# A change to a kernel

A Trainium2 kernel in raw Bass. Each change is traced through the code before it is run; then its result is given, and at the end why.

## The inputs

From the reference program:

~~~python
D_MODEL = 1024
BATCH = 1
SEQ = 512
DEPTH = 1
CTX_LEN = 256
GRID_W = 64
EXPAND = 2
D_INNER = EXPAND * D_MODEL
D_FOURIER = D_INNER // 4
FOURIER_GROUP = 64
N_FOURIER_GROUPS = D_FOURIER // FOURIER_GROUP
D_SSD = D_INNER - D_FOURIER
SSD_HEAD_DIM = 64
N_SSD_HEADS = D_SSD // SSD_HEAD_DIM
N_BC_GROUPS = 4
HEADS_PER_GROUP = N_SSD_HEADS // N_BC_GROUPS
D_STATE = 128
CONV_K = 3
CONV_CH = D_SSD + 2 * N_BC_GROUPS * D_STATE
CHUNK = 128
D_PROJ = 2 * D_FOURIER + D_SSD + CONV_CH + 2 * N_SSD_HEADS
PROJ_SPLITS = (D_FOURIER, 2 * D_FOURIER, 2 * D_FOURIER + D_SSD, 2 * D_FOURIER + D_SSD + CONV_CH)
EPS = 1e-6
DEPTH_2 = 2
HEAD_DIM = 64
HG_HEADS = 4
HG_WIDTH = HG_HEADS * HEAD_DIM
HG_CHUNK = 64
ATT_HEADS = 8
ATT_KV_HEADS = 2
ATT_WIDTH = ATT_HEADS * HEAD_DIM
ATT_KV_WIDTH = ATT_KV_HEADS * HEAD_DIM
WINDOW = 128
ROPE_THETA = 10000.0
SG_GROUPS = 4
SG_WIDTH = SG_GROUPS * HEAD_DIM
SG_CHUNK = 128
MIX_WIDTH = HG_WIDTH + ATT_WIDTH + SG_WIDTH
D_FF = 2816
N_NORMS = 8
def setup_inputs(seed=0):
    out = dict(first_inputs(seed))
    for name, value in second_inputs(seed + 1).items():
        if name != "x":
            out[name + "_2"] = value
    return out
def setup_inputs(seed=0):
    import zlib
    import numpy as np
    out = dict(_drawn_inputs(seed))
    spreads = {}
    factors = {'ctx': 8.0,
     'c_ctx': 8.0,
     'conv_b': 4.689,
     'd_skip': 4.04,
     'ssd_norm_w': 2.971,
     'b_fourier': 24.215,
     'attn_sinks_2': 8.0,
     'sg_ln_gain_2': 3.16,
     'hgrn_norm_gain_2': 3.584}
    for name, (base, spread) in spreads.items():
        noise = np.random.default_rng([zlib.crc32(name.encode()), seed]).standard_normal(out[name].shape)
        drawn = base * np.exp(spread * noise) if base else spread * noise
        out[name] = __import__('jax').numpy.asarray(drawn.astype(out[name].dtype))
    for name, factor in factors.items():
        out[name] = (out[name] * factor).astype(out[name].dtype)
    return out
~~~

## The kernel

This version passes the check below. Parts that the changes do not touch are left out, as marked.

~~~python
from contextlib import ExitStack
import numpy as np
import concourse.bass as bass
from concourse import mybir
F32 = mybir.dt.float32
F32R = mybir.dt.float32r
I32 = mybir.dt.int32
U8 = mybir.dt.uint8
ALU = mybir.AluOpType
ACT = mybir.ActivationFunctionType
AX = mybir.AxisListType
P = 128
SEQ = 512
CTX = 256
HALF = SEQ // 2
D = 1024
KT = D // P
EPS = 1e-6
SLOTS = 3
ADA_SLOTS = 7
ADA_SPLIT = 4
TURNED = 7
# ... lines 23 to 26 left out
UNIT = 8
DEPTH = 2
# ... lines 29 to 44 left out
ADA_T = 3 * KT
# ... lines 46 to 57 left out
for _layer in range(DEPTH):
    STREAM += [(("gu", _layer, 0), 2 * FT, KT), (("down", _layer, 0), KT, FT),
               (("in2", _layer), IN_T, KT), (("out2", _layer), KT, KT),
# ... lines 61 to 70 stand in the diff
        first[name], tile[name] = block, tiles
        block += n * k
        tiles += n
# ... lines 74 to 76 left out
    bank, earlier, last, ring = [], [], {}, 0
# ... lines 78 to 103 left out
    def done(self, name, *keys, bank_of=None):
        s = self.sem(name)
        self.n[name] += 1
        for key in keys:
            assert (name, key) not in self.values, (name, key)
            self.values[name, key] = self.n[name]
        if bank_of is not None:
            self.freed[bank_of] = (name, self.n[name])
        return s, 1
    def after(self, name, key):
        if self.counted is None:
            return self.sem(name), 1
        return self.sem(name), self.counted[0][name, key]
# ... lines 117 to 121 left out
LEVELS = [1, 2, 4, 8, 16, 32, 64]
C_ID, C_ONE, C_BLK, C_ROT, C_TRI, C_BELOW = range(0, 6 * P, P)
# ... lines 124 to 127 left out
C_COLS = C_LOW + 1
def fixed_tables():
    p, f = np.arange(P)[:, None], np.arange(P)[None, :]
    table = np.zeros((P, C_COLS), np.float32)
# ... lines 132 to 148 left out
    part = 2 * np.pi * np.outer(c, c) / 64
# ... lines 150 to 154 left out
    dft_c = blocks.reshape(P, 2 * P).astype(np.float32)
# ... lines 156 to 162 left out
P1_FIN, P1_C, P1_D, P1_DTB = P1_BF + 4, P1_BF + 12, P1_BF + 28, P1_BF + 52
P1_COLS = P1_DTB + 2
def build(nc, a, out, counted, stages):
    first_block, first_tile, units = stream_plan(stages)
    acc_of, earlier = accumulators(stages)
    ctx = ExitStack()
    with ctx:
        ev = Events(nc, ctx, counted)
        done, after, bank_free = ev.done, ev.after, ev.bank_free
        base = -(-nc.sbuf_base // 32) * 32
        def at(name, offset, shape, dt=F32):
            return nc.alloc_sbuf_tensor_at(name, [P, *shape], dt, offset=base + offset)
        def loads(*names):
            return {n: ctx.enter_context(nc.semaphore(f"loaded_{n}")) for n in names}
        KB = 1024
# ... lines 178 to 184 left out
        CONST = 96 * KB
        DYN = CONST + 15 * KB
        table = at("table", CONST, [C_COLS])
        masks = at("masks", CONST + 5 * KB, [len(LEVELS) + 1, P], U8)
# ... lines 189 to 192 left out
        masks_f = at("masks_f", DYN + 28 * KB, [len(LEVELS) + 1, P])
        par2 = at("par2", CONST + 6 * KB, [DEPTH, P2_COLS])
# ... lines 195 to 201 left out
        SM = DYN + 94 * KB
# ... lines 203 to 235 left out
        x_scaled = at("x_scaled", DYN, [KT, SEQ])
# ... lines 237 to 247 left out
        dft_c = at("dft_c", CONST + 10 * KB, [2 * P])
# ... lines 249 to 273 left out
        par1 = at("par1", SM, [P1_COLS])
        mod = at("mod", SM + 1216, [ADA_T, 2])
# ... lines 276 to 280 left out
        ada_raw = [at(f"ada_raw{i}", o, [UNIT, P]) for i, o in
                   enumerate((36 * KB, 40 * KB, 44 * KB, DYN + 72 * KB, DYN + 76 * KB, DYN + 36 * KB, DYN + 88 * KB))]
# ... lines 283 to 292 stand in the diff
        ple_lo = at("ple_lo", DYN + 24 * KB, [PLE_T, SEQ], F32R)
        diagonal = [at(f"diagonal{i}", DYN + 92 * KB + KB * i, [2, P]) for i in range(2)]
        ident = table[:, C_ID:C_ID + P]
        ones = table[:, C_ONE:C_ONE + P]
        blk64 = table[:, C_BLK:C_BLK + P]
        rot = table[:, C_ROT:C_ROT + P]
        banks = ctx.enter_context(nc.psum_tensor("banks", [P, 8, SEQ], F32))
        bank = [banks[:, i] for i in range(8)]
        acc = bank
        norm_bank = bank[4]
        mix_bank = bank[5:]
        rot_bank = [bank[i] for i in (2, 7, 4, 7, 6)]
        turn_bank = [norm_bank, mix_bank[2]]
        inv_post = banks[:, 4:6, 0:HALF]
        y_normed = banks[:, 4:6, HALF:SEQ]
        mod_bank = [bank[i] for i in (0, 1, 2, 3, 6, 7)]
        ctx_bank = [norm_bank, mix_bank[0]]
        raw_loaded = [ctx.enter_context(nc.semaphore(f"raw_loaded{i}")) for i in range(SLOTS)]
        ada_landed = [ctx.enter_context(nc.semaphore(f"ada_loaded{i}")) for i in range(ADA_SLOTS)]
        unit_split = ctx.enter_context(nc.semaphore("unit_split"))
        ld = loads("par1", "ctx", "dft_c", "dft_t", "x_again", "table", "masks", "par2", "pos", "h", *[f"mix{i}" for i in range(DEPTH)],
# ... lines 314 to 316 left out
        def ada_loaded(u):
            return ada_landed[u % ADA_SLOTS], 16 * (u // ADA_SLOTS + 1)
        def unit_loaded(u):
            return raw_loaded[u % SLOTS], 16 * ((u - WHOLE_UNITS) // SLOTS + 1)
        split_units = units - WHOLE_UNITS
# ... lines 322 to 326 left out
        def _(sp):
            for u in range(WHOLE_UNITS):
                if u in (12, 16):
# ... lines 330 to 337 stand in the diff
                    sp.dma_start(raw[:, i], a["stream"][r * SLOTS + (WHOLE_UNITS + i)]).then_inc(raw_loaded[i], 16)
            for k in range(0, KT, 2):
                sp.wait_ge(*after("h_new", ("last", k + 1)))
                sp.dma_start(out[:, k:k + 2], h[:, k:k + 2]).then_inc(stored, 16)
            sp.wait_ge(stored, 16 * (KT // 2))
        @block.gpsimd
        def _(pool):
            unit_high = ev.sem("unit_high")
            split = [WHOLE_UNITS]
            def low_part(i):
                for s in (slice(n, n + 2) for n in range(0, UNIT, 2)):
                    piece = pool.tensor_tensor(wlo[:, i, s], raw[:, i, s], whi[:, i, s].bitcast(F32), ALU.subtract)
                return piece
            def low_parts(upto):
                while split[0] < upto:
                    u = split[0]
                    pool.wait_ge(unit_high, u + 1 - WHOLE_UNITS)
# ... lines 355 to 416 left out
        def _(act):
            cast, last_copy = [WHOLE_UNITS], []
            def high_parts(upto):
                while cast[0] < min(upto, units):
                    u = cast[0]
                    act.wait_ge(*unit_loaded(u))
                    if u >= WHOLE_UNITS + SLOTS:
                        act.wait_ge(*after("product", ("unit", u - SLOTS)))
                    act.activation(whi[:, u % SLOTS], raw[:, u % SLOTS], ACT.Copy)\
                        .then_inc(*done("unit_high", ("unit", u)))
                    cast[0] += 1
# ... lines 428 to 533 left out
            def attention(layer):
# ... lines 535 to 548 left out
                def turned(i):
# ... lines 550 to 586 left out
            def first_block_act():
                act.dma_start(par1[:, :], a["par1"]).then_inc(ld["par1"], 16)
                act.dma_start(h[:, :, :], a["x"].rearrange("p (k t) -> p k t", t=SEQ)).then_inc(ld["h"], 16)
                act.dma_start(ctx_raw[:, :, :], a["ctx"].rearrange("p (k t) -> p k t", t=CTX)).then_inc(ld["ctx"], 16)
                act.dma_start(table[:, :], a["table"]).then_inc(ld["table"], 16)
                act.wait_ge(ld["par1"], 16)
                act.activation(c_silu[:, :, :], par1[:, P1_C:P1_C + 2 * KT].rearrange("p (k c) -> p k c", c=2), ACT.Silu)\
                    .then_inc(*done("c_silu", 0))
                act.wait_ge(*after("c_silu", 0))
                act.activation(c_parts[:, :, 0:2], c_silu[:, :, :], ACT.Copy).then_inc(*done("c_silu", "high"))
                log_and_exp()
                def ada_high(u):
                    act.wait_ge(*ada_loaded(u))
                    if u in ADA_BEFORE:
                        act.wait_ge(*after("product", ("unit", ADA_BEFORE[u])))
                    act.activation(ada_hi[:, ADA_SLOT[u]], ada_raw[u % ADA_SLOTS][:, :, :], ACT.Copy).then_inc(*done("ada_high", u))
                def rows_out(n):
                    act.wait_ge(*after("product", ("ada", n)))
                    if n < 4:
# ... lines 606 to 617 stand in the diff
                    act.activation(xhi[:, k], x_scaled[:, k], ACT.Copy).then_inc(*done("in_high", (k, 0)))
                    act.wait_ge(*after("in_scaled", (k, 1)))
                    act.activation(ctx_hi[:, k], ctx_scaled[:, k], ACT.Copy).then_inc(*done("in_high", (k, 1)))
                ada_high(0)
                ada_high(1)
# ... lines 623 to 647 stand in the diff
                modulated(3)
                high_parts(WHOLE_UNITS + 2)
# ... lines 650 to 656 stand in the diff
                        lower_bounds()
                    if m >= ZF0:
# ... lines 659 to 661 left out
                    if m == DT0:
                        act.activation(dt_raw[:, 0:SEQ], acc[acc_of[t]][:], ACT.Identity, bias=par1[:, P1_DTB:P1_DTB + 1])\
                            .then_inc(*done("dt_raw", 0, bank_of=t))
                        act.activation(dt_raw[:, SEQ:], ctx_bank[0][:, 0:CTX], ACT.Identity,
                                       bias=par1[:, P1_DTB:P1_DTB + 1]).then_inc(*done("dt_raw", 1))
                    elif U0 <= m < ZF0:
                        act.activation(u_in[:, m - U0], acc[acc_of[t]][:], ACT.Copy).then_inc(*done("u", m - U0, bank_of=t))
                    elif m >= ZF0:
                        act.activation(zf[:, m - ZF0], acc[acc_of[t]][:], ACT.Silu).then_inc(*done("zf", m - ZF0, bank_of=t))
# ... lines 671 to 674 left out
                    if m == U0:
                        act.wait_ge(*after("conv_out", C0 + 3))
                        act.dma_start(dft_t[:, :, :], a["dft_t"].rearrange("p (i t) -> p i t", t=SEQ)).then_inc(ld["dft_t"], 16)
# ... lines 678 to 691 left out
                for b in range(DT_ROWS // 16):
                    for e in range(2):
                        act.dma_start(bias_pieces[e::2, b], dt[3][16 * b:16 * b + 16, 0:SEQ].rearrange("r (i f) -> r i f", f=P))\
                            .then_inc(ld["masks"], 16)
                for n in range(2 * GROUPS):
                    g, d = divmod(n, 2)
                    if n == 6:
                        act.wait_ge(ld["masks"], 16 * (1 + 2 * (DT_ROWS // 16)))
# ... lines 700 to 813 left out
            def mix1_high_part(t):
                act.wait_ge(*after("mix1", t))
                if t == 0:
                    act.wait_ge(*after("product", ("in1b", ST - 1)))
# ... lines 818 to 836 left out
            def token_steps():
# ... lines 838 to 844 left out
                act.activation(y_decay[:, :, 0], y[:, :, 0:HEADS], ACT.Copy)
                act.activation(y_decay[:, :, 1], y[:, ::-1, HEADS:DT_ROWS], ACT.Copy)
# ... lines 847 to 856 stand in the diff
            def turn_angles():
                act.wait_ge(*after("prepared", "angles"))
# ... lines 859 to 861 left out
            for layer in range(DEPTH):
                for s in range(4):
                    q = (layer, s)
                    if s == 3:
                        act.dma_start(ple_raw[:, :, :], a["ple"][layer].rearrange("p (k t) -> p k t", t=SEQ))\
                            .then_inc(ld[f"ple{layer}"], 16)
                    norm_in(q, par2[:, layer, P2_NORM + 16 * s:P2_NORM + 16 * s + KT])
                    high_parts(units_to(q) + SLOTS + 3)
                    inverse_root((("pre", q), D, norm_bank[:], inv_rms[:]))
                    high_parts(units_to(q) + SLOTS + 4)
                    if s in (0, 2):
                        gu = ("gu", layer, s // 2)
                        for j in range(FT):
                            tile_ready(gu, 2 * j + 1, KT)
                            act.wait_ge(*after("gate_scaled", (q, j)))
                            act.activation(tmp[0][:], tmp[0][:], ACT.Silu).then_inc(*done("silu", (q, j)))
                            act.wait_ge(*after("act_formed", (q, j)))
                            act.activation(act_hi[:, j], tmp[1][:], ACT.Copy).then_inc(*done("act_high", (q, j)))
                            if j == 0:
                                high_parts(units_to(q) + SLOTS + 5)
                        y_out(("down", layer, s // 2), q, FT, y_over_x)
                    elif s == 1:
                        act.dma_start(mixpar[:, :], a["mixpar"][layer]).then_inc(ld[f"mix{layer}"], 16)
# ... lines 885 to 933 left out
        def _(v):
# ... lines 935 to 1153 left out
            def prepare():
# ... lines 1155 to 1157 left out
                v.wait_ge(ld["par2"], 16)
# ... lines 1159 to 1177 left out
                v.tensor_tensor(small[:, 14:16], small[:, 16:18], small[:, 8:10], ALU.subtract).then_inc(*done("prepared", "lb"))
# ... lines 1179 to 1186 left out
            def prepare_angles():
                ready = lambda key: v.wait_ge(*after("prepared", key))
                v.wait_ge(ld["table"], 16)
                v.wait_ge(ld["pos"], 16)
                v.tensor_copy(turns[:], pos[:].bitcast(I32)).then_inc(*done("prepared", "pos"))
                ready("pos")
                v.tensor_scalar(angle[:], turns[:], table[:, C_INV:C_INV + 1], None, ALU.mult)\
# ... lines 1194 to 1199 left out
                for name, dst, turn in (("cos", cos_t, 0.25), ("sin", sin_t, 0.0)):
# ... lines 1201 to 1215 left out
                    ready((name, 6))
                    v.tensor_scalar(dst[:], dst[:], -3.1415925, None, ALU.max)\
                        .then_inc(*done("prepared", (name, 7), *(["angles"] if name == "sin" else [])))
            def first_block_dve():
                v.wait_ge(*after("c_silu", "high"))
                v.tensor_tensor(c_parts[:, :, 2:4], c_silu[:, :, :], c_parts[:, :, 0:2].bitcast(F32), ALU.subtract)\
                    .then_inc(*done("start_step", ("c_low", 0)))
                def ada_low(u):
                    v.wait_ge(*after("ada_high", u))
                    if u in ADA_BEFORE:
                        v.wait_ge(*after("product", ("unit", ADA_BEFORE[u])))
                    v.tensor_tensor(ada_lo[:, ADA_SLOT[u]], ada_raw[u % ADA_SLOTS][:, :, :], ada_hi[:, ADA_SLOT[u]].bitcast(F32),
                                    ALU.subtract).then_inc(*done("ada_low", u))
# ... lines 1229 to 1237 left out
                def normed(key, dst, src, inverse):
                    n, t = src.shape[1:]
                    v.tensor_tensor(dst, src, inverse.unsqueeze(1).broadcast_to([P, n, t]), ALU.mult)\
                        .then_inc(*done("start_step", ("x_normed", key)))
                def modulation_half(e):
# ... lines 1243 to 1256 stand in the diff
                def in_low(k):
                    for c, (src, hi, lo) in enumerate(((x_scaled, xhi, xlo), (ctx_scaled, ctx_hi, ctx_lo))):
                        v.wait_ge(*after("in_high", (k, c)))
                        v.tensor_tensor(lo[:, k], src[:, k], hi[:, k].bitcast(F32), ALU.subtract).then_inc(*done("in_low", (k, c)))
                ada_low(0)
                ada_low(1)
# ... lines 1263 to 1298 stand in the diff
                    ctx_modulated(k)
                in_low(KT - 2)
# ... lines 1301 to 1306 stand in the diff
                    if m == B0 + 2:
                        v.wait_ge(*after("mod_turned", "gate"))
                        v.tensor_tensor(mod[:, 2 * KT:], bank[6][:, 0:2 * KT].rearrange("p (m c) -> p m c", c=2),
                                        par1[:, P1_ADA + 2 * KT:P1_ADA + ADA_T].unsqueeze(2).broadcast_to([P, KT, 2]), ALU.add)\
                            .then_inc(*done("start_step", ("mod", "gate")))
# ... lines 1312 to 1330 left out
                for m in range(FT4):
                    t = first_tile["four"] + m
                    v.wait_ge(*after("product", ("four", m)))
                    v.scalar_tensor_tensor(zf[:, m], acc[acc_of[t]][:], par1[:, P1_BF + m:P1_BF + m + 1], zf[:, m],
# ... lines 1335 to 1366 left out
                v.wait_ge(ld["x_again"], 16)
# ... lines 1368 to 1469 left out
            def own_scale(g):
# ... lines 1471 to 1473 left out
                v.tensor_tensor(cbd, cbt[g % 2][:, :, :],
                                ident.unsqueeze(1).broadcast_to([P, 4, P]), ALU.mult).then_inc(*done("cb_diag", (g, 0)))
# ... lines 1476 to 1523 left out
            def mix1_low_part(t):
                v.wait_ge(*after("mix1_high", t))
                v.tensor_tensor(mix1_lo(t), mix1(t), mix1_hi(t).bitcast(F32), ALU.subtract)\
# ... lines 1527 to 1532 left out
            def norm_tile(t):
                if t % 3 == 0:
                    v.wait_ge(*after("inverse", ("ssd", t // 3)))
                v.scalar_tensor_tensor(zs[:, t], zs[:, t], par1[:, P1_SSD + t:P1_SSD + t + 1], tmp[0][:],
                                       ALU.mult, ALU.mult).then_inc(*done("mix1", FT4 + t))
            v.memset(small[:, 0:1], EPS).then_inc(*done("eps", 0))
            first_block_dve()
            def gains(layer, n):
                return par2[:, layer, P2_NORM + 8 * n:P2_NORM + 8 * n + 8]
            before = None
            for layer in range(DEPTH):
                for s in range(4):
                    q = (layer, s)
                    if before is None:
                        boundary("first", None, q, par1[:, P1_FIN:P1_FIN + KT], gains(layer, 2 * s))
# ... lines 1548 to 1553 left out
                    if s in (0, 2):
                        gu = ("gu", layer, s // 2)
                        for j in range(FT):
                            t = first_tile[gu] + 2 * j
                            v.wait_ge(*after("product", (gu, 2 * j)))
                            v.tensor_tensor(tmp[0][:], acc[acc_of[t]][:], inv_rms[:], ALU.mult)\
                                .then_inc(*done("gate_scaled", (q, j), bank_of=t))
                            v.wait_ge(*after("product", (gu, 2 * j + 1)))
# ... lines 1562 to 1572 left out
                    elif s == 1:
                        def projected(m):
                            t = first_tile["in2", layer] + m
                            v.wait_ge(*after("product", (("in2", layer), m)))
# ... lines 1577 to 1631 left out
        def _(pe):
            def product(stage, tiles, k_tiles, hi, lo, source, key, after_first=None, leading=False, after_tile=None):
# ... lines 1634 to 1636 left out
                for ms, k in order:
                    x_h, x_l = (hi[:, k], lo[:, k]) if hi is not None else (mix1_hi(k), mix1_lo(k))
                    if leading and k == 0 and ms[0] == 0:
                        for e in range(2):
                            s = slice(e * HALF, e * HALF + HALF)
                            for m in ms:
                                t = first_tile[stage] + m
                                if e == 0 and earlier[t] is not None:
                                    pe.wait_ge(*(bank_free(earlier[t]) or (ev.sem("product"), 1)))
# ... lines 1646 to 1652 left out
                                pe.matmul(acc[acc_of[t]][:, s], whi[:, u % SLOTS, i], x_h[:, s], start=(e == 0), stop=False,
                                          skip_group_check=True)
                                pe.matmul(acc[acc_of[t]][:, s], wlo[:, u % SLOTS, i], x_h[:, s], start=False, stop=False,
                                          skip_group_check=True)
# ... lines 1657 to 1659 left out
                            pe.wait_ge(*(bank_free(earlier[t]) or (ev.sem("product"), 1)))
# ... lines 1661 to 1670 left out
                    for m in ms:
# ... lines 1672 to 1675 left out
                        mm = pe.matmul(acc[acc_of[t]][:], whi[:, u % SLOTS, i], x_l, start=False, stop=(k == k_tiles - 1),
                                       skip_group_check=leading and m < leads)
# ... lines 1678 to 1784 left out
            def attention(layer):
# ... lines 1786 to 1819 left out
                def values(i):
# ... lines 1821 to 1832 left out
                    mm.then_inc(*done("att_o", (layer, "part", i), *([(layer, t)] if n == 3 else [])))
# ... lines 1834 to 1847 left out
            def gating_step(layer, m):
                if m == 12:
                    pe.wait_ge(*after("sg_act", ("gelu", layer)))
                    for g in range(2):
                        mm = pe.matmul(acc[2][:], ones, z[:, 10 + g], start=(g == 0), stop=(g == 1))
# ... lines 1853 to 1870 left out
            def first_block_pe():
                pe.wait_ge(*after("start_step", ("c_low", 0)))
                def modulation(u):
                    n, k = divmod(2 * u, KT)
                    if u in ADA_SLOT:
                        pe.wait_ge(*after("ada_low", u))
                        for part in (ada_hi, ada_lo):
                            for i in range(2):
                                mm = pe.matmul(mod_bank[n][0:4, :], c_parts[:, k + i], part[:, ADA_SLOT[u], 4 * i:4 * i + 4],
                                               start=(k == 0 and i == 0 and part is ada_hi),
                                               stop=(k == KT - 2 and i == 1 and part is ada_lo), skip_group_check=True)
                    else:
                        pe.wait_ge(*ada_loaded(u))
                        for i in range(2):
                            mm = pe.matmul(mod_bank[n][0:2, :], c_silu[:, k + i], ada_raw[u % ADA_SLOTS][:, 4 * i:4 * i + 4],
                                           start=False, stop=(k == KT - 2 and i == 1), skip_group_check=True)
                    mm.then_inc(*done("product", ("unit", u), *([("ada", n)] if k == KT - 2 else [])))
                def gate_rows_part(n, ks):
                    for k in ks:
                        u = (n * KT + k) // 2
                        if k % 2 == 0:
                            pe.wait_ge(*ada_loaded(u))
                        mm = pe.matmul(mod_bank[n][0:2, :], c_silu[:, k], ada_raw[u % ADA_SLOTS][:, k % 2 * 4:k % 2 * 4 + 4],
                                       start=(k == 0), stop=(k == KT - 1))
                        if k % 2:
# ... lines 1896 to 1934 stand in the diff
                for j in range(FT4):
                    wave_tokens(j)
# ... lines 1937 to 1943 left out
                product("four", FT4, FT4, four_hi, four_lo, "four", lambda k: k,
# ... lines 1945 to 1948 left out
            def rest_of_out():
                for m in range(OUT1_LEADS, KT):
# ... lines 1951 to 1953 left out
                    for k in range(MIX_T):
                        u, i = place("out1", m, k, MIX_T, OUT1_LEADS)
                        if i == 0:
                            pe.wait_ge(unit_split, u + 1 - WHOLE_UNITS)
# ... lines 1958 to 1961 left out
                        keys = [("unit", u)] * (i == UNIT - 1) + [("out1", m)] * (k == MIX_T - 1)
                        if keys:
                            mm.then_inc(*done("product", *keys))
            def context_states(m):
                for n in (2 * m, 2 * m + 1):
                    g = n // 2
                    pe.wait_ge(*after("ctx_weighted", n))
                    pe.wait_ge(*(after("h0", n - 4) if n >= 4 else after("four_formed", n)))
                    for i in range(2):
# ... lines 1971 to 1977 stand in the diff
                        dst, cdst = acc[acc_of[first_tile["in1a"] + m]][:], ctx_bank[m][:, 0:CTX]
                        if i == 0:
                            pe.wait_ge(unit_split, u + 1 - WHOLE_UNITS)
                        if m == 0:
                            pe.wait_ge(*after("in_low", (k, 1)))
                        w_h, w_l = whi[:, u % SLOTS, i], wlo[:, u % SLOTS, i]
                        first, last = k == 0, k == KT - 1
                        pe.matmul(dst, w_h, xhi[:, k], start=first, stop=False)
                        pe.matmul(dst, w_h, xlo[:, k], start=False, stop=False)
                        pe.matmul(cdst, w_h, ctx_hi[:, k], start=first, stop=False)
                        pe.matmul(cdst, w_h, ctx_lo[:, k], start=False, stop=False)
                        pe.matmul(cdst, w_l, ctx_hi[:, k], start=False, stop=last)
                        mm = pe.matmul(dst, w_l, xhi[:, k], start=False, stop=last)
# ... lines 1991 to 1998 stand in the diff
                if counted and earlier[t] >= ADA_T:
                    pe.wait_ge(*bank_free(earlier[t]))
                if with_ctx and m >= 2:
                    pe.wait_ge(*(after("dt_raw", 1) if m == 2 else after("conv", m - 2)))
                pe.wait_ge(unit_split, u + 1 - WHOLE_UNITS)
# ... lines 2004 to 2013 left out
                mm.then_inc(*done("product", ("unit", u), (stage, m)))
            def turn_conv(m):
                pe.wait_ge(*after("conv_out", m))
                pe.wait_ge(*(after("conv_tok", m - 1) if m > B0 else after("start_step", ("mod", "gate"))))
                buf = conv[m % 2]
                turn(mix_bank[1], buf if m >= XS0 else b_x[:, m - B0])
                for i in range(2):
                    mm = pe.transpose(mix_bank[2][:, i * P:(i + 1) * P], buf[:, SEQ + i * P:SEQ + (i + 1) * P], ident)
                mm.then_inc(*done("conv_turned", m))
            def wave_tokens(j):
                if j == 0:
                    pe.wait_ge(ld["dft_c"], 16)
# ... lines 2026 to 2033 left out
            def wave(j):
                if j == 0:
                    pe.wait_ge(ld["dft_t"], 16)
# ... lines 2037 to 2039 left out
                for c, cols in enumerate((slice(0, HALF + 1), slice(HALF + 1, SEQ))):
                    for i in range(4):
                        mm = pe.matmul(bank[4 + j][:, cols], four_tok[:, j, i, c], dft_t[:, i, cols], start=(i == 0), stop=(i == 3),
                                       skip_group_check=True)
# ... lines 2044 to 2296 left out
~~~

## The check

Each version is built for the chip and then run in the instruction-level simulator with its race detector on. The run must end, and the outputs must be finite and agree with the reference within bounds. A version can fail by a data race, a semaphore race, a deadlock, NaN or inf, wrong values, a read of memory that it has not written, or a refusal by the build. The simulator fills memory that was never written with NaN and refuses most reads of bytes that still belong to an earlier tile. The race detector takes semaphore waits and drains, with what follows from them, as order. Queue order serves between TensorE's matmuls and transposes, except in the row-tile case below; on another engine it does not order a compute instruction's write after an earlier compute instruction's read, whatever the distance. It also counts as data races, when nothing orders them, two engines on one PSUM bank and 32-partition quadrant, reads included; two matmuls from different row tiles of one tiling mode into one bank and quadrant; and two Pool instructions in which different Q7 cores both read or both write the same 16 partitions, the cores being counted from each operand's start partition. A wait on an engine's compute instruction covers its earlier compute instructions. Most reads of SBUF or PSUM bytes last written under another tensor's name are refused, padding included.

## Change 1, to the kernel above

~~~diff
--- before.py
+++ after.py
@@ -61,10 +61,10 @@
                (("gu", _layer, 1), 2 * FT, KT), (("down", _layer, 1), KT, FT),
                (("gate", _layer), KT, KT), (("proj", _layer), KT, PLE_T)]
 WHOLE_UNITS = ADA_T * KT // UNIT
+GATE_UNITS = 4
 ADA_UNITS = WHOLE_UNITS * 2 // 3
-ADA_WHOLE = (3, 5, 7, 9, 11, 13)
-ADA_SLOT = {0: 0, 1: 1, 2: 2, 4: 3, 6: 0, 8: 1, 10: 2, 12: 3, 14: 2, 15: 3}
-ADA_BEFORE = {6: 0, 8: 1, 10: 2, 12: 4, 14: 10, 15: 12}
+ADA_SLOT = {0: 0, 1: 1, 3: 2, 4: 3, 6: 0, 8: 1, 9: 0, 10: 1, 12: 2, 14: 3, 15: 2}
+ADA_BEFORE = {6: 0, 8: 1, 9: 6, 10: 8, 12: 3, 14: 4, 15: 12}
 def stream_plan(stages):
     first, tile, block, tiles = {}, {}, 0, 0
     for name, n, k in stages:
@@ -283,10 +283,10 @@
         ada_hi = at("ada_hi", 48 * KB, [ADA_SPLIT, UNIT, P], F32R)
         ada_lo = at("ada_lo", 64 * KB, [ADA_SPLIT, UNIT, P], F32R)
         mod_rows = at("mod_rows", DYN + 40 * KB, [D * 2])
-        gate_rows = at("gate_rows", DYN + 32 * KB, [D])
+        gate_rows = at("gate_rows", DYN + 32 * KB, [SEQ])
+        gate_sum = at("gate_sum", DYN + 34 * KB, [SEQ])
         c_silu = at("c_silu", DYN + 24 * KB, [KT, 2])
         c_parts = at("c_parts", DYN + 24 * KB + 64, [KT, 4], F32R)
-        join = at("join", DYN + 24 * KB + 192, [2])
         ctx_total = at("ctx_total", DYN + 27 * KB, [CTX])
         ple_raw = at("ple_raw", DYN + 16 * KB, [PLE_T, SEQ])
         ple_hi = at("ple_hi", DYN + 20 * KB, [PLE_T, SEQ], F32R)
@@ -330,8 +330,13 @@
                     for i in ((0,) if u == 12 else (1, 2)):
                         sp.dma_start(raw[:, i], a["stream"][WHOLE_UNITS + i]).then_inc(raw_loaded[i], 16)
                 if u >= ADA_SLOTS:
-                    sp.wait_ge(*(after("ada_low", u - ADA_SLOTS) if u - ADA_SLOTS in ADA_SLOT else after("product", ("unit", u - ADA_SLOTS))))
+                    sp.wait_ge(*(after("ada_low", u - ADA_SLOTS) if u - ADA_SLOTS in ADA_SLOT else
+                                 after("product", ("unit", u - ADA_SLOTS)) if u - ADA_SLOTS < ADA_UNITS else after("gate_added", (u - ADA_SLOTS, 1))))
                 sp.dma_start(ada_raw[u % ADA_SLOTS][:, :, :], a["stream"][u]).then_inc(ada_landed[u % ADA_SLOTS], 16)
+                if u == 20:
+                    sp.dma_start(dft_c[:, :], a["dft_c"]).then_inc(ld["dft_c"], 16)
+                    sp.dma_start(masks_f[:, :, :], a["masks"].rearrange("p (l f) -> p l f", f=P)).then_inc(ld["masks"], 16)
+                    sp.dma_start(par2[:, :, :], a["par2"].rearrange("l p c -> p l c")).then_inc(ld["par2"], 16)
             with sp.Fori(1, split_units // SLOTS) as r:
                 for i in range(SLOTS):
                     sp.wait_ge(unit_split, r * SLOTS + (i + 1 - SLOTS))
@@ -606,12 +611,13 @@
                         act.activation(mod_rows[0:4, n * SEQ:(n + 1) * SEQ], mod_bank[n][0:4, :], ACT.Copy)\
                             .then_inc(*done("mod_rows", n))
                     else:
-                        act.activation(gate_rows[0:2, (n - 4) * SEQ:(n - 3) * SEQ], mod_bank[n][0:2, :], ACT.Copy)\
+                        act.activation(gate_rows[0:2, :], mod_bank[n][0:2, :], ACT.Copy)\
                             .then_inc(*done("mod_rows", n))
                 def modulated(k):
                     if k in (0, 4):
                         act.wait_ge(*after("start_step", ("in_scale", k // 4)))
-                        act.wait_ge(*after("start_step", ("x_normed", k // 4)))
+                    if k in (0, 4, 6):
+                        act.wait_ge(*after("start_step", ("x_normed", k // 2)))
                     act.activation(x_scaled[:, k], x_scaled[:, k], ACT.Identity, bias=mod[:, k, 0:1], scale=in_scale[:, k, 0:1])\
                         .then_inc(*done("in_high", ("x_in", k)))
                     act.wait_ge(*after("in_high", ("x_in", k)))
@@ -623,25 +629,25 @@
                 act.wait_ge(ld["h"], 16)
                 for e in range(2):
                     act.activation(x_sq[:, 4 * e:4 * e + 4], h[:, 4 * e:4 * e + 4], ACT.Square).then_inc(*done("x_sq", ("x", e)))
-                ada_high(2)
                 act.wait_ge(ld["ctx"], 16)
                 act.activation(ctx_sq[:, :, :], ctx_raw[:, :, :], ACT.Square).then_inc(*done("x_sq", "ctx"))
+                ada_high(3)
                 ada_high(4)
                 act.wait_ge(*after("eps", 0))
                 inverse_root(("x", D, norm_bank[:], norm_bank[:]))
                 ada_high(6)
+                rows_out(0)
+                ada_high(8)
                 inverse_root(("ctx", D, mix_bank[0][:, 0:CTX], mix_bank[0][:, 0:CTX]))
-                ada_high(8)
-                rows_out(0)
+                ada_high(9)
                 ada_high(10)
                 rows_out(1)
+                high_parts(WHOLE_UNITS + 1)
                 ada_high(12)
                 rows_out(2)
-                high_parts(WHOLE_UNITS + 1)
                 ada_high(14)
                 modulated(0)
                 ada_high(15)
-                load_masks()
                 modulated(1)
                 rows_out(3)
                 modulated(2)
@@ -650,7 +656,6 @@
                 for k in range(4, KT):
                     modulated(k)
                 high_parts(WHOLE_UNITS + SLOTS)
-                rows_out(4)
                 for m in range(IN1A_T):
                     if m == 2:
                         rows_out(5)
@@ -847,10 +852,6 @@
                 act.activation(dt_tok[:, :, :], bank[2][:, 4 * 64:].rearrange("p (i r) -> p i r", r=64)[:, :, HEADS:DT_ROWS],
                                ACT.Copy).then_inc(*done("dt_act", ("dt_tok", 0)))
             eps = small[:, 0:1]
-            def load_masks():
-                act.dma_start(dft_c[:, :], a["dft_c"]).then_inc(ld["dft_c"], 16)
-                act.dma_start(masks_f[:, :, :], a["masks"].rearrange("p (l f) -> p l f", f=P)).then_inc(ld["masks"], 16)
-                act.dma_start(par2[:, :, :], a["par2"].rearrange("l p c -> p l c")).then_inc(ld["par2"], 16)
             def lower_bounds():
                 act.wait_ge(*after("prepared", "logits"))
                 act.activation(small[:, 8:12], small[:, 8:12], ACT.Exp).then_inc(*done("prepared_act", "logits"))
@@ -1243,14 +1244,28 @@
                     new, scales, k = slice(0, 12) if e == 0 else slice(12, 16), slice(8 + 4 * e, 12 + 4 * e), slice(4 * e, 4 * e + 4)
                     n = new.stop - new.start
                     v.wait_ge(*after("mod_turned", e))
-                    v.tensor_tensor(mod[:, new], bank[TURNED][:, 2 * new.start:2 * new.stop].rearrange("p (m c) -> p m c", c=2),
+                    turned = bank[TURNED][:, 4 * new.start:4 * new.stop].rearrange("p (m c) -> p m c", c=4)
+                    v.tensor_tensor(mod[:, new], turned[:, :, 0:2],
                                     par1[:, P1_ADA + new.start:P1_ADA + new.stop].unsqueeze(2).broadcast_to([P, n, 2]), ALU.add)\
-                        .then_inc(*done("start_step", ("mod", e)))
+                        .then_inc(*done("start_step", ("mod_high", e)))
+                    v.wait_ge(*after("start_step", ("mod_high", e)))
+                    v.tensor_tensor(mod[:, new], mod[:, new], turned[:, :, 2:4], ALU.add).then_inc(*done("start_step", ("mod", e)))
                     v.wait_ge(*after("start_step", ("mod", e)))
                     v.scalar_tensor_tensor(in_scale[:, k], mod[:, scales], 1.0,
                                            par1[:, P1_NORM + 4 * e:P1_NORM + 4 * e + 4].unsqueeze(2).broadcast_to([P, 4, 2]),
                                            ALU.add, ALU.mult).then_inc(*done("start_step", ("in_scale", e)))
                     v.wait_ge(*after("start_step", ("in_scale", e)))
+                def gate_terms(u):
+                    v.wait_ge(*ada_loaded(u))
+                    for i in range(2):
+                        k = 2 * (u - ADA_UNITS) + i
+                        w = ada_raw[u % ADA_SLOTS][:, 4 * i:4 * i + 4].rearrange("p j f -> p (j f)")
+                        if k == 0:
+                            v.tensor_scalar(gate_sum[:], w, c_silu[:, k, 0:1], None, ALU.mult).then_inc(*done("gate_added", (u, i)))
+                        else:
+                            v.wait_ge(*after("gate_added", (u, i - 1) if i else (u - 1, 1)))
+                            v.scalar_tensor_tensor(gate_sum[:], w, c_silu[:, k, 0:1], gate_sum[:], ALU.mult, ALU.add)\
+                                .then_inc(*done("gate_added", (u, i)))
                 def ctx_modulated(k):
                     v.tensor_scalar(ctx_scaled[:, k], ctx_scaled[:, k], in_scale[:, k, 1:2], mod[:, k, 1:2], ALU.mult, ALU.add)\
                         .then_inc(*done("in_scaled", (k, 1)))
@@ -1263,36 +1278,36 @@
                 x_half(0)
                 x_half(1)
                 squares_added(("x", "pair"), x_sq[:, 0:2], x_sq[:, 0:2], x_sq[:, 4:6])
-                ada_low(2)
                 v.wait_ge(*after("x_added", ("x", "pair")))
                 squares_added(("x", "all"), inv_rms[:], x_sq[:, 0], x_sq[:, 1])
+                ada_low(3)
+                ada_low(4)
                 v.wait_ge(*after("x_sq", "ctx"))
                 ctx_half(4)
                 ctx_half(2)
                 squares_added(("ctx", "all"), ctx_total[:], ctx_sq[:, 0], ctx_sq[:, 1])
-                v.wait_ge(ld["table"], 16)
-                v.tensor_tensor(join[0:4], ident[0:4, 0:2], ident[0:4, 2:4], ALU.add).then_inc(*done("start_step", ("c_low", "join")))
-                ada_low(4)
                 ada_low(6)
                 v.wait_ge(*after("inverse", "x"))
                 v.wait_ge(*after("x_added", ("x", "all")))
                 normed(0, x_scaled[:, 0:4], h[:, 0:4], norm_bank[:])
                 ada_low(8)
+                ada_low(9)
                 ada_low(10)
-                normed(1, x_scaled[:, 4:], h[:, 4:], norm_bank[:])
                 v.wait_ge(*after("inverse", "ctx"))
                 normed("ctx", ctx_scaled[:, :, :], ctx_raw[:, :, :], mix_bank[0][:, 0:CTX])
+                normed(2, x_scaled[:, 4:6], h[:, 4:6], norm_bank[:])
                 ada_low(12)
                 modulation_half(0)
                 v.wait_ge(*after("start_step", ("x_normed", "ctx")))
                 ctx_modulated(0)
                 ada_low(14)
-                ada_low(15)
                 ctx_modulated(1)
                 in_low(0)
+                ada_low(15)
                 ctx_modulated(2)
                 in_low(1)
                 ctx_modulated(3)
+                normed(3, x_scaled[:, 6:], h[:, 6:], norm_bank[:])
                 modulation_half(1)
                 for k in range(4, KT):
                     in_low(k - 2)
@@ -1301,6 +1316,8 @@
                 in_low(KT - 1)
                 v.wait_ge(ld["masks"], 16)
                 v.tensor_copy(masks[:, :, :], masks_f[:, :, :]).then_inc(*done("masks", 0))
+                for u in range(ADA_UNITS, ADA_UNITS + GATE_UNITS):
+                    gate_terms(u)
                 for m in range(B0, U0):
                     if m == B0 + 1:
                         prepare()
@@ -1896,39 +1913,43 @@
                             mm.then_inc(*done("product", ("unit", u), *([("ada", n)] if k == KT - 1 else [])))
                 def turn_rows(n):
                     pe.wait_ge(*after("mod_rows", n))
-                    if n == 0:
-                        pe.wait_ge(*after("start_step", ("c_low", "join")))
                     for m in range(4 * n, 4 * n + 4):
                         if n < 4:
-                            mm = pe.matmul(bank[TURNED][:, 2 * m:2 * m + 2], mod_rows[0:4, m * P:(m + 1) * P], join[0:4],
-                                           start=True, stop=True)
+                            mm = pe.transpose(bank[TURNED][:, 4 * m:4 * m + 4], mod_rows[0:4, m * P:(m + 1) * P], ident[0:4, 0:4])
                         else:
                             c = m - 2 * KT
-                            mm = pe.matmul(bank[6][:, 2 * c:2 * c + 2], gate_rows[0:2, c * P:(c + 1) * P], ident[0:2, 0:2],
-                                           start=True, stop=True)
+                            mm = pe.transpose(bank[6][:, 2 * c:2 * c + 2], gate_rows[0:2, (c - 4) * P:(c - 3) * P], ident[0:2, 0:2])
                     if n in (2, 3, 5):
                         mm.then_inc(*done("mod_turned", {2: 0, 3: 1, 5: "gate"}[n]))
-                for u in range(4):
+                def gate_columns():
+                    pe.wait_ge(*after("gate_added", (ADA_UNITS + GATE_UNITS - 1, 1)))
+                    for c in range(4):
+                        pe.matmul(bank[6][:, 2 * c:2 * c + 2], gate_sum[:, c * P:c * P + P], ones[:, 0:2], start=True, stop=True)
+                for u in range(3):
                     modulation(u)
                 pe.wait_ge(ld["table"], 16)
                 sum_features("x", after("x_added", ("x", "all")), norm_bank[:], [inv_rms[:]])
-                modulation(4)
+                for u in range(3, 6):
+                    modulation(u)
                 sum_features("ctx", after("x_added", ("ctx", "all")), mix_bank[0][:, 0:CTX], [ctx_total[:]])
-                for u in range(5, 12):
+                modulation(6)
+                turn_rows(0)
+                for u in range(7, 11):
                     modulation(u)
-                    if u in (9, 11):
-                        turn_rows(0 if u == 9 else 1)
+                turn_rows(1)
+                modulation(11)
+                modulation(12)
                 turn_rows(2)
-                for u in range(12, ADA_UNITS):
-                    modulation(u)
-                in_leads(lambda: turn_rows(3))
+                modulation(13)
+                modulation(14)
+                in_leads((lambda: modulation(15), None, lambda: turn_rows(3)))
                 for m in range(ZF0):
                     if m >= IN1A_LEADS:
                         in_tile("in1a", m, m < C0)
-                    if m < 2:
-                        gate_rows_part(4 + m, range(KT))
+                    if m == 1:
+                        gate_rows_part(5, range(KT))
                     elif m == 2:
-                        turn_rows(4)
+                        gate_columns()
                         turn_rows(5)
                     if B0 <= m - 2 < C0:
                         turn_conv(m - 2)
@@ -1971,7 +1992,7 @@
                         mm = pe.matmul(bank[4 + n % 4][:, 0:GC], ctx_b_tok[:, i, g * P:(g + 1) * P], ctx_weighted[n % 2][:, i],
                                        start=(i == 0), stop=(i == 1))
                     mm.then_inc(*done("state", n))
-            def in_leads(turn_last):
+            def in_leads(between):
                 for k in range(KT):
                     for m in range(IN1A_LEADS):
                         u, i = place("in1a", m, k, KT, IN1A_LEADS)
@@ -1991,8 +2012,8 @@
                         keys = [("unit", u)] * (i == UNIT - 1) + [("in1a", m)] * last
                         if keys:
                             mm.then_inc(*done("product", *keys))
-                    if k == 0:
-                        turn_last()
+                    if k < len(between) and between[k]:
+                        between[k]()
             def in_tile(stage, m, with_ctx):
                 t, u = first_tile[stage] + m, first_block[stage] // UNIT + m
                 dst, cdst = acc[acc_of[t]][:], ctx_bank[m % 2][:, 0:CTX]
~~~

### Trace

1. The diff, hunk by hunk.
 - Constants: `GATE_UNITS = 4`; new `ADA_SLOT` and `ADA_BEFORE`.
 - Buffers: `gate_rows` becomes [512] at DYN+32K, `gate_sum` [512] is added at DYN+34K, and `join` goes.
 - SP: the reuse wait for units from 16 on is now `gate_added`; the `dft_c`, `masks_f` and `par2` loads move here after u == 20.
 - ACT: `gate_rows` copy, `x_normed` waits by key k//2, new order of `ada_high` and `rows_out`; `load_masks` and `rows_out(4)` go.
 - DVE: `modulation_half` adds two column pairs; `gate_terms`; `normed(1)` is split into `normed(2)` and `normed(3)`, with 3 after `ctx_modulated(3)`; `gate_terms` loop after the masks copy.
 - PE: `turn_rows` uses transposes, `gate_columns`, new unit order, and `in_leads` with the tuple `between`.

2. Slots of the split weights. Slot 0 is used by 0, 6, 9; slot 1 by 1, 8, 10; slot 2 by 3, 12, 15; slot 3 by 4, 14. `ADA_BEFORE` gives 6:0, 9:6, 8:1, 10:8, 12:3, 15:12, 14:4, each the previous user. Both `ada_high` and `ada_low` wait for that product. The first unit of each n (0, 4, 8, 12) is split, so its `ada_hi` matmul has `start=True`; unsplit units 2, 5, 7, 11, 13 only add. This closes.

3. SP ring of 7. Unit 7 waits `ada_low` 0, unit 9 waits product 2, unit 12 product 5, unit 14 product 7, unit 18 product 11, unit 20 product 13, unit 22 `ada_low` 15, unit 23 `gate_added` (16,1). `gate_terms(16)` needs only unit 16 and the DVE's earlier work, and PE needs unit 23 only in `gate_rows_part(5)` at m == 1. No cycle comes from this ring by itself.

4. Buffers. `gate_rows` covers DYN+32K to 34K, `gate_sum` 34K to 36K, and `ada_raw[5]` starts at 36K, so they do not overlap. The tenants of DYN+28K..32K before `masks_f` are partly in left-out lines; nothing printed collides.

5. Gate arithmetic. `gate_sum[p, jf]` is the sum over k of w times `c_silu[:, k, 0:1]`, chained by waits on `gate_added`. `gate_columns` reduces partitions with `ones[:, 0:2]` into bank 6 columns 0 to 7. `turn_rows(5)` has m = 20..23, c = 4..7, `gate_rows` columns (c-4)*P, bank 6 columns 8 to 15. Column 1 now repeats column 0; its readers are not printed. Operands are SBUF inputs and a PSUM output on PE, which is legal.

6. Turned rows. `bank[TURNED]` takes 4 columns per m, 64 in all. Rows 0:2 carry the high part of c, rows 2:4 the low part; `modulation_half` adds both pairs, with a wait on `mod_high` between. Each instruction has one PSUM input. The transposes need `ident`, and PE waits `ld["table"]` after unit 2. This closes.

7. ACT's waits on the normalised x. `modulated(0)` waits `x_normed` 0, `modulated(4)` waits 2, `modulated(6)` waits 3. The DVE writes keys 0 (tiles 0 to 3), 2 (4, 5), 3 (6, 7). The keys match.

8. Where does the late `normed(3)` get its inverse? `normed(3, x_scaled[:, 6:], h[:, 6:], norm_bank[:])` reads `norm_bank = bank[4]`, filled by `inverse_root(("x", D, norm_bank[:], norm_bank[:]))`. Is bank 4 still untouched then? `ctx_bank = [norm_bank, mix_bank[0]]`, and in `in_leads` `cdst = ctx_bank[m][:, 0:CTX]`. At k = 0, m = 0 PE issues `pe.matmul(cdst, w_h, ctx_hi[:, k], start=first, stop=False)` into bank 4, columns 0 to 255.
 PE's waits before it are `unit_split` and `after("in_low", (0, 1))`. Unit split depends on ACT's `high_parts(WHOLE_UNITS + 1)` and Pool. The DVE order is `in_low(0)`, `ada_low(15)`, `ctx_modulated(2)`, `in_low(1)`, `ctx_modulated(3)`, `normed(3)`. So the increment that frees PE comes before the read.

9. Does another edge order the pair? Before `in_leads`, PE waits `ada_low` 14 at latest, also earlier than `normed(3)`. From the other side, the DVE's `in_low(1)` waits for ACT's `modulated(1)`, behind `ada_high(15)`, which waits only product 12. Neither direction is ordered. PE writes bank 4 in all quadrants while the DVE reads all 128 partitions of it. The Trainium skill's PSUM page says that two engines on one bank and quadrant collide, and that software must guard with semaphores. In the old order `normed(1)` stood before `ada_low(12)`, ahead of any lead product. This is a data race, and it would also feed a context product into x tiles 6 and 7.

10. `between = (modulation(15), None, turn_rows(3))`. After k = 0, unit 15: `ada_low(15)` follows `in_low(0)`, so it is reachable. k = 1 needs `in_low(1)`, also reachable. `turn_rows(3)` runs after the k = 2 matmuls. With m == 0, k = 2 waits `after("in_low", (2, 1))`. The DVE forms `in_low(2)` in `for k in range(4, KT): in_low(k - 2)`, after `modulation_half(1)`, which does `v.wait_ge(*after("mod_turned", 1))`. That key is incremented only by `turn_rows(3)`. PE waits for the DVE and the DVE for PE: a deadlock, certain on every schedule.

11. Which is met first? The DVE passes `normed(3)` before it stops at `mod_turned` 1, and PE passes its k = 0 writes, and k = 1, before it stops at k = 2. Both racing accesses thus execute before the hang. Nothing printed in steps 2 to 7 stops either engine earlier.

12. Forecast: the version fails. Two certain faults exist. The unordered use of PSUM bank 4 by DVE `normed(3)` and PE's first context lead matmul comes first in execution; the cycle at k = 2 behind it would hang the run if the race were not reported as it happens. The race ranks first, the deadlock second.

Verdict before the run: it fails with a data race (chance of passing: 2 in 100).

### Result

The version failed with a data race.

~~~text
PsumBankConflict: PSUM bank conflict (core 0): DVE READ(banks) and the earlier PE WRITE(banks) both use PSUM bank 4, partitions 0-31, and nothing orders them: the earlier instruction is PE instruction #69 and engine DVE is only synchronized with PE instructions through #58.
Prior Instruction I-7634 :  PE Matmult out=[dt.float32@banks_set+2048:[[4096, 128], [1, 256]]] in=[dt.float32r@ctx_hi_105_set:[[2048, 128], [1, 256]], dt.float32r@wlo_51_set:[[3072, 128], [1, 128]]] start_tensor_calc=False stop_tensor_calc=False tile_size=(128, 128) tile_position=(0, 0) 
Current Instruction I-3997 : DVE TensorTensor out=[dt.float32@x_scaled_109_set+3072:[[4096, 128], [1, 1024]]] in=[dt.float32@h_55_set+3072:[[4096, 128], [1, 1024]], dt.float32@banks_set+2048:[[4096, 128], [0, 2], [1, 512]]] op=AluOpType.mult  update:S[start_step]++1
~~~

## Trying a fix

Steps 8 and 9 found this: the DVE read is `normed(3)` of `norm_bank`, and PE #69 is a first lead's `ctx_hi` product, ordered only through #58. The read moves before `in_low(0)`, which frees that product. Step 10's cycle is also cured: `turn_rows(3)` follows k = 1.

~~~diff
--- before.py
+++ after.py
@@ -1303,4 +1303,5 @@
                 ada_low(14)
                 ctx_modulated(1)
+                normed(3, x_scaled[:, 6:], h[:, 6:], norm_bank[:])
                 in_low(0)
                 ada_low(15)
@@ -1308,5 +1309,4 @@
                 in_low(1)
                 ctx_modulated(3)
-                normed(3, x_scaled[:, 6:], h[:, 6:], norm_bank[:])
                 modulation_half(1)
                 for k in range(4, KT):
@@ -1943,5 +1943,5 @@
                 modulation(13)
                 modulation(14)
-                in_leads((lambda: modulation(15), None, lambda: turn_rows(3)))
+                in_leads((lambda: modulation(15), lambda: turn_rows(3)))
                 for m in range(ZF0):
                     if m >= IN1A_LEADS:
~~~

PE's wait on `in_low` (0, 1) now covers the last DVE read of bank 4. `turn_rows(3)` needs `rows_out(3)`, which needs only unit 15 and `modulated(1)`, so `modulation_half(1)` is released before k = 2. The remaining risk is buffer reuse: `gate_terms` reads units 16 to 19 late and writes `gate_sum` on all partitions, and likely neighbours of those bytes are in left-out lines. Chance of passing: 66 in 100.

The patched version passed the check.

The run confirms that both cures together suffice; neither hunk ran alone, and the patched version was not run on a chip. The buffer reuse that the forecast feared raised no report. The patch cures both faults without adding a wait. It gives up the late place of `normed(3)` behind the first two `in_low` calls, and the lead products of k = 2 ahead of `turn_rows(3)`. The split of `normed(1)` stays.

## Why change 1 failed

The deciding rule is that two engines may use one PSUM bank and quadrant only where semaphore waits or drains, with what follows from them, order the two uses, whatever name or columns each uses. It stands in the check's terms and on the PSUM page of the Trainium skill. Before the change, `normed(1)` stood ahead of `in_low(0)`, so PE's wait protected the bank.

The second fault's rule: a step that releases another engine must be issued before any wait that needs that engine's later work.

On a chip. The lead matmul can overwrite columns 0 to 255 of the inverse root or collide with the read, so x tiles 6 and 7 would be harmed, and the cycle of step 10 would then hang the run (not run).

The trace in hindsight. The forecast of a data race was right; steps 8 and 9 decided it.
False, step 9: "which waits only product 12"; `ada_high` also does `act.wait_ge(*ada_loaded(u))`. For unit 15 that load depends on `ada_low(8)`, an earlier step of the DVE, so it adds no later PE order. The DVE's own wait for `mod_turned` 0 does reach past product 12, to `turn_rows(2)`, but that is still ahead of the lead products.
False, step 5: "its readers are not printed"; the add of `bank[6][:, 0:2 * KT]` into `mod[:, 2 * KT:]` is printed and takes both columns. Later readers of that column, if any, are left out.
Incomplete, step 6: "Rows 0:2 carry the high part of c" holds only for the split units; an unsplit unit adds the product of the whole `c_silu` into rows 0:2. The conclusion of the step stands.
Step 4 rested partly on left-out lines.
The deadlock of step 10 follows from the code, but no run showed it: the failing version stopped at the race, and the patched version has `turn_rows(3)` after k = 1, before the k = 2 wait.

To carry over. When a read of a PSUM bank is moved later on its engine, check whether an increment now ahead of it releases TensorE to write that bank under another name, here `ctx_bank[0]` for `norm_bank`. When a step is hung between the trips of a product loop, check that no earlier trip waits, directly or through another engine, for what that step signals.
